# A change to a kernel

A Trainium2 kernel in raw Bass. Each change is traced through the code before it is run; then its result is given, and at the end why.

## The inputs

From the reference program:

~~~python
D_MODEL = 1024
BATCH = 1
SEQ = 128
DEPTH = 2
DEC_BATCH = 1
DEC_SEQ = 512
PAST_LEN = 128
GRID_W = 64
N_HEADS = 8
HEAD_DIM = 64
W_ATT = N_HEADS * HEAD_DIM
NA_ROWS = 8
NA_COLS = 16
NA_SPAN = 2 * NA_COLS
ROPE_BASE = 10000.0
Q_BLOCK = 128
W_CONV = 512
CONV_K = 31
W_POOL = 512
POOL_WINDOWS = (2, 4, 8, 16)
POOL_GROUP = W_POOL // len(POOL_WINDOWS)
W_SGU = 512
SGU_GROUPS = 4
SGU_GROUP_W = W_SGU // SGU_GROUPS
SGU_CHUNK = 128
N_BRANCH = 4
BRANCH_W = 512
N_EXPERTS = 16
EC_CAPACITY = 2
D_EXPERT = 1024
EPS = 1e-6
NEG_INF = -1e30
IN_SIZES = (W_ATT, W_ATT, W_ATT, 2 * W_CONV, W_POOL, W_SGU, W_SGU, N_BRANCH * D_MODEL)
D_IN = sum(IN_SIZES)
IN_SPLITS = tuple(int(s) for s in np.cumsum(IN_SIZES)[:-1])
kernel_name = "hybrid_diffusion_parallel_mixer_step"
_drawn_inputs = setup_inputs
def setup_inputs(seed: int = 0) -> dict:
    key = jax.random.key(seed)
    ks = iter(jax.random.split(key, 40))
    nrm = lambda shape, s: jax.random.normal(next(ks), shape, jnp.float32) * s
    D = D_MODEL
    return {
        'x_prompt': nrm((BATCH, SEQ, D), 1.0),
        'x_sample': nrm((DEC_BATCH, DEC_SEQ, D), 1.0),
        'cache_k': nrm((DEC_BATCH, DEPTH, N_HEADS, PAST_LEN, HEAD_DIM), 1.0),
        'cache_v': nrm((DEC_BATCH, DEPTH, N_HEADS, PAST_LEN, HEAD_DIM), 1.0),
        'c': nrm((DEC_BATCH, D), 1.0),
        'c_ctx': nrm((D,), 1.0),
        'w_ada': nrm((DEPTH, D, 6 * D), 0.5 * D ** -0.5),
        'b_ada': nrm((DEPTH, 6 * D), 0.02),
        'norm1_g': 1.0 + nrm((DEPTH, D), 0.02),
        'w_in': nrm((DEPTH, D, D_IN), D ** -0.5),
        'rpb': nrm((DEPTH, N_HEADS, 2 * NA_ROWS - 1, 2 * NA_COLS - 1), 0.1),
        'conv_w': nrm((DEPTH, CONV_K, W_CONV), CONV_K ** -0.5),
        'conv_b': nrm((DEPTH, W_CONV), 0.02),
        'conv_ln_g': 1.0 + nrm((DEPTH, W_CONV), 0.02),
        'conv_ln_b': nrm((DEPTH, W_CONV), 0.02),
        'pool_w': nrm((DEPTH, len(POOL_WINDOWS), POOL_GROUP, POOL_GROUP), POOL_GROUP ** -0.5),
        'pool_scale': 1.0 + nrm((DEPTH, W_POOL), 0.02),
        'sgu_ln_g': 1.0 + nrm((DEPTH, W_SGU), 0.02),
        'sgu_ln_b': nrm((DEPTH, W_SGU), 0.02),
        'sgu_w': nrm((DEPTH, SGU_GROUPS, SGU_CHUNK, SGU_CHUNK), SGU_CHUNK ** -0.5),
        'sgu_b': 1.0 + nrm((DEPTH, SGU_GROUPS, SGU_CHUNK), 0.02),
        'w_branch': nrm((DEPTH, N_BRANCH, BRANCH_W, D), BRANCH_W ** -0.5),
        'w_out': nrm((DEPTH, D, D), D ** -0.5),
        'norm2_g': 1.0 + nrm((DEPTH, D), 0.02),
        'w_router': nrm((DEPTH, D, N_EXPERTS), D ** -0.5),
        'w1': nrm((DEPTH, N_EXPERTS, D, D_EXPERT), D ** -0.5),
        'w3': nrm((DEPTH, N_EXPERTS, D, D_EXPERT), D ** -0.5),
        'w2': nrm((DEPTH, N_EXPERTS, D_EXPERT, D), D_EXPERT ** -0.5),
        'final_g': 1.0 + nrm((D,), 0.02),
    }
def setup_inputs(seed=0):
    import zlib
    import numpy as np
    out = dict(_drawn_inputs(seed))
    spreads = {}
    factors = {'cache_k': 3.915,
     'cache_v': 3.288,
     'norm1_g': 2.902,
     'rpb': 8.0,
     'conv_b': 7.116,
     'conv_ln_g': 8.0,
     'conv_ln_b': 21.395,
     'pool_scale': 8.0,
     'sgu_ln_g': 8.0,
     'sgu_ln_b': 8.0,
     'sgu_b': 8.0,
     'norm2_g': 6.863,
     'final_g': 7.448}
    for name, (base, spread) in spreads.items():
        noise = np.random.default_rng([zlib.crc32(name.encode()), seed]).standard_normal(out[name].shape)
        drawn = base * np.exp(spread * noise) if base else spread * noise
        out[name] = __import__('jax').numpy.asarray(drawn.astype(out[name].dtype))
    for name, factor in factors.items():
        out[name] = (out[name] * factor).astype(out[name].dtype)
    return out
~~~

## The kernel

This version passes the check below. Parts that the changes do not touch are left out, as marked.

~~~python
from contextlib import ExitStack
import numpy as np
import concourse.bass as bass
# ... lines 4 to 9 stand in the diff
P = 128
LAYERS = 2
D = 1024
KC = D // P
LAT, CTX = 512, 128
TOK = LAT + CTX
HALF = TOK // 2
TT = TOK // P
HEADS, HD = 8, 64
# ... lines 19 to 21 left out
BC = BW // P
# ... lines 23 to 27 left out
PLEN = PPAD + LAT + PPAD + CTX + PPAD
PCTX = PPAD + LAT + PPAD
NE = 16
CAPL, CAPC = 2 * LAT // NE, 2 * CTX // NE
CAP = CAPL + CAPC
HALVES = 2 * NE
# ... lines 34 to 44 left out
ADA_BLOCKS = 12
ADA_EARLY = (4, 4)
# ... lines 47 to 57 left out
HK = KC // 2
# ... lines 59 to 68 left out
EXP_BLOCKS = 6
FIRST_BLOCKS, LOOP_BLOCKS, LAST_BLOCKS = 4, 3 * (HALVES - 2), 2
STAGES = 4
SLOT_OF, FILL_OF, MIX_AT, EXP_AT, BLOCK_AT = [], [], [], [], [{}, {}]
# ... lines 73 to 103 left out
def staged_before(l, n):
# ... lines 105 to 111 stand in the diff
SQ_AT, ADD_AT, NORM_AT = {}, {}, {}
# ... lines 113 to 125 stand in the diff
    v_turned=5, v_tok=5, prob_pad=1, bias_built=24,
    s_done=20, s_ready=40, p_exp=40, p_norm=40, p_turned=40, pt_ready=40, o_done=20, o_ready=8,
    h_sum=4, h_third=1, sum_ready=104, gate_step=182, gate_copy=104, gate_sum=104, gate_sig=32, br_done=8, br_terms=12, br_sums=48, br_step=84, br_copy=48, br_sum=48, br_read=32, br_used=24, out_done=8, ctx_out_done=2, x_mixed=8, xc_mixed=2, ctx_squared=2, ctx_norm_sum=1, ctx_var=1, ctx_root=1, xc_norm=1, hc_act=4, hc_pool=4,
# ... lines 129 to 135 stand in the diff
        out[name] = at
        at += n
    return out, at
PAR, NPAR = _layout([("b_ada", 48), ("g1", KC), ("g2", KC), ("conv_b", BC), ("conv_g", BC),
# ... lines 140 to 148 left out
def step_kernel(nc, a):
    with ExitStack() as ctx:
        def sb(name, n):
            return ctx.enter_context(nc.sbuf_tensor(name, [P, n], F32))
        def sem(name):
            return ctx.enter_context(nc.semaphore(name))
        ring = sb("ring", SLOTS * 4096)
        region_x = sb("region_x", KC * TOK)
        hT = sb("hT", KC * TOK)
        region_m = sb("region_m", KC * TOK)
        region_b = sb("region_b", 3 * BC * TOK + BC * 656)
        region_r = sb("region_r", 7168)
# ... lines 161 to 163 left out
        sig = sb("sig", 2 * TOK)
        rstd = sb("rstd", 656)
# ... lines 166 to 169 left out
        PS = [ctx.enter_context(nc.psum_tensor(f"ps{i}", [P, 2, 512], F32)) for i in range(4)]
# ... lines 171 to 176 left out
        ones, ident, perm = con("ones", P), con("ident", P), con("perm", P)
        cosT, sinT = con("cos", LAT), con("sin", LAT)
        mod3 = mod[:, :].rearrange("p (c g) -> p c g", g=2)
        msc = mscale[:, :].rearrange("p (n k g) -> p n k g", n=2, g=2)
        sq2 = sq[:, :].rearrange("p (b t) -> p b t", b=2)
# ... lines 182 to 192 left out
        mod_next = sig[:, 0:96].rearrange("p (c g) -> p c g", g=2)
        ada_part = small[:, 80:112].rearrange("p (m g c) -> p m g c", m=4, g=4)
        zp = region_r[:, 0:4 * PLEN].rearrange("p (c t) -> p c t", c=BC)
        zp_flat = region_r[:, 0:4 * PLEN]
# ... lines 197 to 213 left out
        BK = BC // 2
# ... lines 215 to 244 left out
        ctx_sq = sig[:, 128:128 + KC * CTX].rearrange("p (k t) -> p k t", k=KC)
        nmax, rsum, rinv = small[:, 0:2], small[:, 2:4], small[:, 4:6]
        stats6 = small[:, 8:38].rearrange("p (t s) -> p t s", t=TT)
        stats2 = small[:, 38:48].rearrange("p (t s) -> p t s", t=TT)
# ... lines 249 to 258 stand in the diff
        HC = 4 * CAP
# ... lines 260 to 266 stand in the diff
        best_at = region_r[0:NE, 1408:1408 + CAP]
# ... lines 268 to 278 stand in the diff
        stage_in = [sem(f"stage_in{i}") for i in range(STAGES)]
        x_in = [sem("x_in0"), sem("x_in1")]
# ... lines 281 to 290 stand in the diff
            pool_d poolw_done pool_ready sgu_norm sgu_mixed sgu_ready turned roped
            v_turned v_tok prob_pad bias_built
            s_done s_ready p_exp p_norm p_turned pt_ready o_done o_ready
            h_sum h_third sum_ready gate_step gate_copy gate_sum gate_sig br_done br_terms br_sums br_step br_copy br_sum br_read br_used out_done ctx_out_done x_mixed xc_mixed ctx_squared ctx_norm_sum ctx_var ctx_root xc_norm hc_act hc_pool
# ... lines 295 to 301 stand in the diff
            n = {}
            def inc(ins, name=own, by=1):
                n[name] = n.get(name, 0) + by
                ins.then_inc(S[name], by)
                return n[name]
            def link(ins, name=own):
                eng.wait_ge(S[name], inc(ins, name))
            return link, inc
        def needs(eng, l):
            def need(name, n):
                eng.wait_ge(S[name], l * PER_LAYER[name] + n)
            return need
        @block.sync
        def _(sp):
# ... lines 316 to 324 left out
            for l in range(LAYERS):
# ... lines 326 to 338 left out
                for n, (name, p) in enumerate(MIX_ORDER[l]):
# ... lines 340 to 346 left out
                    if (l, n) == (0, 0):
                        sp.dma_start(first_block, a["w_conv0"]).then_inc(first_in, 16)
# ... lines 349 to 353 left out
                for n in range(SLOTS):
                    load(EXP_AT[l] + n, expert_block(n))
                need("h2_turned", TT)
                load_stage(SLOTS + 2)
# ... lines 358 to 369 stand in the diff
            sp.wait_ge(stored, 16 * KC)
            sp.wait_ge(kv_stored, 2 * 16 * LAYERS)
        @block.tensor
        def _(pe):
            pending = []
            def mm(*args, **kw):
                ins = pe.matmul(*args, **kw)
                if pending:
                    ins.then_inc(slot_used[pending.pop(0)], 1)
# ... lines 379 to 385 left out
            def columns(split):
                return ((0, 0, HALF), (1, HALF, TOK)) if split == "half" else ((0, 0, LAT), (1, LAT, TOK))
# ... lines 388 to 391 left out
            def norm_sum(key):
                if key[0] == "mix":
                    pe.wait_ge(S["square_used"], ADD_AT[key] + KC - 1)
                    mm(PS[2][:, 0, :], ones, rstd[:, 0:LAT], start=True, stop=True).then_inc(S["norm_sum"], 1)
                    return
                if key[1] == 0:
# ... lines 398 to 412 stand in the diff
                if k >= ACT_CHUNKS and where == "in":
                    pe.wait_ge(S["hc_ready"], (KC - ACT_CHUNKS) * l + k - ACT_CHUNKS + 1)
            def layer(l):
                need = needs(pe, l)
# ... lines 417 to 922 left out
                next_ada(("turn", 1), ("rows", 2), ("turn", 2), ("rows", 3), ("turn", 3))
# ... lines 924 to 931 stand in the diff
                        ins.then_inc(slot_used[pending.pop(0)], 1)
                    return ins
                def turn_rows(g, b=0):
                    if type(g) is int and g < 2:
                        pe.wait_ge(rows_in[0], l * (8 * NE) + 16)
                    else:
                        need("rows_split", g - 1)
                    for k in range(4):
# ... lines 940 to 952 stand in the diff
                        for k in range(KC):
                            for at in range(0, P, WCOLS):
                                z = (m, k, at) == (3, KC - 1, P - WCOLS)
                                ins = (pe.matmul if z else mm)(
# ... lines 957 to 959 left out
                    ins.then_inc(S[done], 1)
                    read(EXP_AT[l] + n)
                def expert_half(i, n, turns, second):
# ... lines 963 to 966 left out
                    if type(i) is not int or i:
                        need("xs_parked", i)
                    turn_rows(i + 2)
                    if type(i) is not int or i:
# ... lines 971 to 977 stand in the diff
                turn_rows(1, 1)
                expert_half(0, 0, 0, False)
# ... lines 980 to 1017 stand in the diff
        @block.scalar
        def _(sc):
# ... lines 1020 to 1022 left out
# ... lines 1023 to 1034 stand in the diff
                sc.activation(ap, ap, ACT.Sqrt).then_inc(S["root_ready"], 1)
            def modulate(l, norm, chunks=range(KC)):
                at = KC * NORM_AT["mix" if norm else "in", l]
                for k in chunks:
# ... lines 1039 to 1043 left out
                    sc.activation(h[:, k, 0:LAT], h[:, k, 0:LAT], ACT.Identity, scale=msc[:, norm, k, 0:1],
                                  bias=mod3[:, 24 * norm + k, 0:1]).then_inc(S["h_ready"], 1)
# ... lines 1046 to 1054 left out
            def layer(l):
# ... lines 1056 to 1073 left out
                def proj_in(q, between=None):
                    a_bank, c_bank, _, d_bank = proj_banks(q)
# ... lines 1076 to 1086 left out
                if l == 0:
# ... lines 1088 to 1093 left out
                    for n in range(4):
# ... lines 1095 to 1098 left out
                        if n == 1:
                            sc.dma_start(params[:, PAR_FIRST:], a["params"][0][:, PAR_FIRST:]).then_inc(S["params_in"], 16)
                            sc.dma_start(consts[:, CON_FIRST:], a["consts"][:, CON_FIRST:]).then_inc(consts_in, 16)
                else:
# ... lines 1103 to 1111 stand in the diff
                    ps = tile_of(name, 2 * (c % 2))
                    if c >= 2:
                        need("conv_in", 2 * (c - 1))
                    for b, t0, t1 in ((0, 0, LAT), (1, LAT, TOK)):
                        sc.activation(sig2[:, c % 2, t0:t1], ps[:, b, 0:t1 - t0], ACT.Sigmoid).then_inc(S["conv_sig"], 1)
                    ada_ps = PS[TILES.index(("ada", 4 + c // 2)) % 3]
                    if c in (1, 2):
# ... lines 1119 to 1125 stand in the diff
                        g, out = 2 * q + m, proj_tile(q, m)
                        sc.activation(zp[:, g, PPAD:PPAD + LAT], out[:, 0:LAT], ACT.Copy).then_inc(S["pool_in"], 1)
                        sc.activation(zp[:, g, PCTX:PCTX + CTX], out[:, LAT:TOK], ACT.Copy).then_inc(S["pool_in"], 1)
# ... lines 1129 to 1155 left out
                def conv_silu(c):
                    need("conv_norm", 2 + c + 1)
                    for t0, at, n in ((0, 0, LAT), (LAT, CCTX, CTX)):
                        last = sc.activation(br_conv[:, c, t0:t0 + n], br_conv[:, c, at:at + n], ACT.Silu,
                                             scale=par("conv_g", BC)[:, c:c + 1],
                                             bias=par("conv_beta", BC)[:, c:c + 1])
                    last.then_inc(S["conv_ready"], 1)
                def pool_out(g):
                    need("poolw_done", g + 1)
                    for b, t0, t1 in ((0, 0, LAT), (1, LAT, TOK)):
                        sc.activation(br_pool[:, g, t0:t1], PS[3][:, b, 0:t1 - t0], ACT.Copy,
                                      scale=par("pool_scale", BC)[:, g:g + 1]).then_inc(S["pool_ready"], 1)
# ... lines 1168 to 1314 left out
                def affinities_in(part):
                    need("aff_turned", part)
                    b, t0, t1 = ((0, 0, LAT), (1, LAT, TOK))[part - 1]
# ... lines 1318 to 1354 left out
                if l + 1 < LAYERS:
                    sc.dma_start(params[:, :], a["params"][l + 1]).then_inc(S["params_in"], 16)
                h_rows_out(2)
                next_ada(("turn", 0))
                exp_affinities(2)
                next_ada(("rows", 1))
                h_rows_out(3)
# ... lines 1362 to 1387 stand in the diff
                        sc.wait_ge(stage_in[at], 16 * (staged_before(l, n) + 1))
# ... lines 1389 to 1400 stand in the diff
        @block.vector
        def _(v):
            link, inc = linker(v, "dve_step")
            def add_square(key, k, n):
                v.wait_ge(S["squared"], SQ_AT[key] + k + 1)
                link(v.tensor_tensor(rstd[:, 0:n], rstd[:, 0:n], sq2[:, k % 2, 0:n], ALU.add), "square_used")
            def inverse_root(key, roots):
                v.wait_ge(S["norm_sum"], NORM_AT[key] + 1)
# ... lines 1409 to 1427 left out
            def modulation(l, norm, g, raw):
                n0, n1 = (0, 4 * ADA_EARLY[l]) if norm == 0 else (4 * ADA_EARLY[l], 48)
                v.wait_ge(S["mod_sum"], ADA_BLOCKS * l + n1 // 4)
                link(v.tensor_tensor(mod3[:, n0:n1, :], raw[:, n0:n1, :],
                                     par("b_ada", 48)[:, n0:n1].unsqueeze(2).broadcast_to([P, n1 - n0, 2]), ALU.add))
                link(v.scalar_tensor_tensor(msc[:, norm], mod3[:, 24 * norm + 8:24 * norm + 16, :], 1.0,
                                            par(g, KC).unsqueeze(2).broadcast_to([P, KC, 2]), ALU.add, ALU.mult),
                     "mod_ready")
            def layer(l):
# ... lines 1437 to 1449 left out
                def sum_tiles(q, step):
                    a_bank, c_bank, b_bank, _ = proj_banks(q)
# ... lines 1452 to 1733 left out
                def top(c, c0, t0, t1, cap):
# ... lines 1735 to 1748 left out
                for c in range(CAPL, CAP, 8):
                    top(c, CAPL, LAT, TOK, CAPC)
# ... lines 1751 to 1767 stand in the diff
                        return
                    at, slot = (n - SLOTS) % STAGES, SLOT_OF[EXP_AT[l] + n]
                    v.wait_ge(stage_in[at], 16 * (staged_before(l, n) + 1))
                    v.wait_ge(slot_used[slot], FILL_OF[EXP_AT[l] + n] + 1)
                    v.tensor_copy(ring[:, slot * 4096:(slot + 1) * 4096], stage[at]).then_inc(slot_loaded[slot], 16)
                v.sem_inc(S["y_copied"], 1)
                for g in range(2):
                    need("rows_turned", g + 1)
                    v.tensor_copy(flat(xs)[:, g * HC:(g + 1) * HC], PS[2][:, g, 0:HC]).then_inc(S["xs_ready"], 1)
                for i in range(HALVES):
                    e, half = divmod(i, 2)
                    need("rows_turned", i + 3)
# ... lines 1780 to 1788 stand in the diff
                        inc(v.tensor_tensor(sil[0], PS[0][:, 1, 0:HC], sil[0], ALU.mult), "b_used")
                    elif e < NE - 1:
                        need("xs_parked", i + 1)
                        v.tensor_copy(flat(xs), xs_next).then_inc(S["xs_ready"], 2)
# ... lines 1793 to 1796 left out
                    if half:
                        link(v.tensor_tensor(flat(act)[:, HC:2 * HC], PS[0][:, 1, 0:HC], sil[1], ALU.mult), "b_used")
                        v.tensor_copy(flat(act)[:, 0:HC], sil[0]).then_inc(S["act_ready"], 2)
                    if i == HALVES - 1:
# ... lines 1801 to 1819 stand in the diff
                layer(l)
            inverse_root(("in", LAYERS), 4 * LAYERS + 1)
            for k in range(KC):
                v.scalar_tensor_tensor(h[:, k, :], x[:, k, :], con("final_g", KC)[:, k:k + 1], rstd[:, 0:TOK],
                                       ALU.mult, ALU.mult).then_inc(out_ready, 1)
        @block.gpsimd
        def _(g):
            link, inc = linker(g, "pool_step")
            def ada_sum(l, n, raw):
                g.wait_ge(S["ada_part_in"], ADA_BLOCKS * l + n + 1)
# ... lines 1830 to 1838 left out
            def modulate_context(l, norm, chunks=range(KC)):
                at = KC * NORM_AT["mix" if norm else "in", l]
                for k in chunks:
# ... lines 1842 to 1845 left out
                    g.tensor_scalar(h[:, k, LAT:TOK], h[:, k, LAT:TOK], msc[:, norm, k, 1:2],
                                    mod3[:, 24 * norm + k, 1:2], ALU.mult, ALU.add).then_inc(S["hc_ready"], 1)
# ... lines 1848 to 1854 stand in the diff
                    ada_sum(l, n, mod3)
# ... lines 1856 to 1860 left out
                g.wait_ge(slot_used[SUM_SLOT], FILL_OF[at_sums] + 1)
# ... lines 1862 to 1892 left out
                def pool_chunk(c):
# ... lines 1894 to 1897 left out
                    for d in range(c + 1):
                        dst = (psum_a, psum_b)[d % 2]
# ... lines 1900 to 1984 left out
                for k in range(4, KC):
                    g.wait_ge(S["mod_ready"], mods(l, 1, k))
                    need("xc_norm", 1)
                    g.tensor_scalar(h[:, k, LAT:TOK], h[:, k, LAT:TOK], msc[:, 1, k, 1:2],
                                    mod3[:, 24 + k, 1:2], ALU.mult, ALU.add).then_inc(S["hc_pool"], 1)
                if l + 1 < LAYERS:
                    for n in range(ADA_EARLY[l + 1]):
# ... lines 1992 to 1998 stand in the diff
                    g.indirect_dma_start(out=xs_rows if e else xs_first, out_offset=None, in_=a["h_tok"],
                                         in_offset=bass.IndirectOffsetOnAxis(ap=slot_row[:, e:e + 1], axis=0))\
                        .then_inc(rows_in[e % 2], 16)
                def split_rows(n):
                    e = min(n, HALVES - 1) // 2
# ... lines 2004 to 2023 stand in the diff
                for i in range(HALVES):
                    n = i + 3
                    if n < HALVES + 2:
# ... lines 2027 to 2040 stand in the diff
    return [(pair, cb) for pair in range(PAIRS) for cb in (0, 1, 2, 3, None)]
# ... lines 2042 to 2049 left out
def _constants():
    half, nf = HD // 2, HD // 4
# ... lines 2052 to 2056 left out
    for part, pos in ((0, tok // GRID_W), (1, tok % GRID_W)):
        ang = (pos[:, None].astype(np.float32) * inv[None, :]).astype(np.float32)
        for s in range(2):
            rows = slice(part * half + s * nf, part * half + (s + 1) * nf)
# ... lines 2061 to 2067 left out
    for var, cb in enumerate((0, 1, 3)):
        col = cb * COLS + qcol
        start = np.clip(col - COLS // 2, 0, GRID_W - COLS)
        key = span_start(cb) + np.arange(32)
# ... lines 2072 to 2092 left out
def kernel(**inputs):
# ... lines 2094 to 2096 left out
    L = LAYERS
    tokens = np.concatenate([i["x_sample"][0], i["x_prompt"][0]], 0)
    w_in = i["w_in"]
    conv = w_in[:, :, 1536:2560].reshape(L, D, 2, BC, P)[:, :, ::-1].transpose(0, 1, 3, 2, 4).reshape(L, D, 1024)
# ... lines 2101 to 2104 left out
    at = {name: n for n, name in enumerate(PHASES)}
    gates = _blocks(w_in[:, :, 4096:], 2 * P).reshape(L, 4, 4, P, 2048)
# ... lines 2107 to 2122 left out
    row = lambda v: np.broadcast_to(v.reshape(L, 1, -1), (L, P, v[0].size))
# ... lines 2124 to 2142 left out
    arrays = {
        "x0": tokens.T.reshape(KC, P, TOK).transpose(1, 0, 2).reshape(P, -1),
        "cond": np.concatenate([np.stack([i["c"][0], i["c_ctx"]], -1).reshape(KC, P, 2).transpose(1, 0, 2)
# ... lines 2146 to 2152 stand in the diff
    arrays = {k: np.ascontiguousarray(v) for k, v in arrays.items()}
    nc = bacc.Bacc("TRN2", target_bir_lowering=False, num_devices=1)
    a = {k: nc.dram_tensor(f"in_{k}", v.shape, F32, kind="ExternalInput").ap() for k, v in arrays.items()}
# ... lines 2156 to 2164 stand in the diff
    r = run(nc, [{f"in_{k}": v for k, v in arrays.items()}], core_ids=[0]).results[0]
    y = r["out_y"].transpose(1, 0, 2).reshape(D, TOK).T
# ... lines 2167 to 2170 left out
~~~

## The check

Each version is built for the chip and then run in the instruction-level simulator with its race detector on. The run must end, and the outputs must be finite and agree with the reference within bounds. A version can fail by a data race, a semaphore race, a deadlock, NaN or inf, wrong values, a read of memory that it has not written, or a refusal by the build. The simulator fills memory that was never written with NaN and refuses most reads of bytes that still belong to an earlier tile.

## Change 1, to the kernel above

~~~diff
--- before.py
+++ after.py
@@ -4,6 +4,7 @@
 from concourse import mybir
 F32 = mybir.dt.float32
 U32 = mybir.dt.uint32
+I32 = mybir.dt.int32
 ALU = mybir.AluOpType
 ACT = mybir.ActivationFunctionType
 AX = mybir.AxisListType.X
@@ -105,7 +106,6 @@
     return l * -(-(EXP_BLOCKS * NE - SLOTS - (n - SLOTS) % STAGES) // STAGES) + (n - SLOTS) // STAGES
 def blocks_of(i):
     return [2 * i, 2 * i + 1, None] if i < 2 else [FIRST_BLOCKS + 3 * (i - 2) + b for b in range(3)]
-TAIL = [("A", k) for k in range(4)] + [("B", k) for k in range(4)] + [("AB", k) for k in range(4, KC)]
 def mods(l, norm, k):
     return k // 2 + 1 if (l, norm) == (0, 0) else 4 + 2 * l + norm
 SQUARES = [("in", 0), ("conv", 0), ("mix", 0), ("in", 1), ("conv", 1), ("mix", 1), ("in", 2)]
@@ -113,13 +113,14 @@
 _sq = _add = _norm = 0
 for _key in SQUARES:
     SQ_AT[_key], ADD_AT[_key] = _sq, _add
-    _sq += BC if _key[0] == "conv" else KC
-    _add += 3 if _key[0] == "conv" else 2 if _key[0] == "in" and _key[1] else KC - 1
+    _later = _key[0] == "in" and _key[1]
+    _sq += 0 if _later else BC if _key[0] == "conv" else KC
+    _add += 0 if _later else 3 if _key[0] == "conv" else KC - 1
     if _key[0] != "conv":
         NORM_AT[_key] = _norm
         _norm += 1
 PER_LAYER = dict(
-    x_stored=16, x_back=16, params_in=16, cache_in=32, ffn_zeroed=32, pads_zero=1,
+    x_stored=16, x_back=16, params_in=16, cache_in=32, pads_zero=1,
     tile_done=13, conv_sig=8, conv_in=8, pool_in=8, u_ready=4, zv_ready=5, q_in=8, k_in=8, v_in=8,
     conv_summed=1, conv_mean=1, conv_centred=8, conv_var=1, conv_norm=6, conv_ready=4,
     pool_d=4, poolw_done=4, pool_ready=8, sgu_norm=5, sgu_mixed=4, sgu_ready=4, turned=8, roped=8,
@@ -129,7 +130,7 @@
     logits=2, logit_rows=2, logit_turned=2, logit_sub=2, aff_exp=2, aff_ready=2, aff_turned=2, aff_copied=2,
     best_found=1, best_turned=1, slot_ready=1, h2_turned=5, h2_tok=5, h2_stored=80,
     rows_turned=34, rows_split=32, xs_parked=32, xs_ready=32, a_done=32, b_done=32, b_used=32, sil_ready=32, act_ready=32,
-    y_done=32, y_copied=33, y_turned=33, y_scaled=34, ffn_in0=16, ffn_in1=16, ffn_turned=12, ffn_added=24, half_added=3)
+    gates_wide=3, gates_in=3, index_ready=1, y_done=32, y_copied=33, y_scaled=32, y_added=15, x_ready=2, sq_act=4, sq_dve=4, sq_sum=2)
 def _layout(parts):
     at, out = 0, {}
     for name, n in parts:
@@ -249,10 +250,8 @@
         vroot = small[:, 48:53]
         merged = region_x[:, :].rearrange("p (k t) -> p k t", k=KC)
         h_tok = region_x[:, :].rearrange("p (t d) -> p t d", t=TT)
-        ffn_tok = h_tok
         xs_half = [region_b[0:CAP, b * 512:(b + 1) * 512] for b in range(2)]
         xs_first, xs_rows = region_b[0:CAP, 0:D], region_r[0:CAP, 640:640 + D]
-        y_tok = region_b[0:CAP, D:2 * D]
         affT = region_r[0:NE, 1664:2304]
         stage = [region_b[:, 2048:6144], region_b[:, 6144:10240], hT[:, 0:4096], region_x[:, 0:4096]]
         xs = region_r[:, 0:KC * CAP].rearrange("p (k c) -> p k c", k=KC)
@@ -260,7 +259,12 @@
         sil = [region_r[:, 3200 + b * HC:3200 + (b + 1) * HC] for b in range(2)]
         xs_next = region_r[:, 3840:3840 + KC * CAP]
         act = region_r[:, 4608:4608 + KC * CAP].rearrange("p (f c) -> p f c", f=KC)
-        yT = region_r[:, 5632:5632 + HC].rearrange("p (k c) -> p k c", k=4)
+        y_gated = [region_r[:, 1664:2304].rearrange("p (k c) -> p k c", k=KC),
+                   region_r[:, 2560:3200].rearrange("p (k c) -> p k c", k=KC)]
+        token_gates = region_b[:, 1024:1664].rearrange("p (k c) -> p k c", k=KC)
+        gates_wide = [hT[:, 4096:4576], hT[:, 4608:5088], region_x[:, 4096:4416]]
+        x_sq = region_x[:, :].rearrange("p (k t) -> p k t", k=KC)
+        index = rstd[0:NE, 176:256].bitcast(I32)
         logit_flat = region_r[:, 2560:3200]
         affW = region_r[0:NE, 640:1280]
         best = region_r[0:NE, 1280:1280 + CAP]
@@ -268,11 +272,7 @@
         aff = rstd[:, 0:80].rearrange("p (t e) -> p t e", t=TT)
         best_raw = region_r[0:NE, 1536:1536 + CAP].bitcast(U32)
         slot_gate = rstd[0:CAP, 80:80 + NE]
-        slot_half = rstd[0:CAP, 112:112 + 2 * NE].bitcast(U32)
         slot_row = rstd[0:CAP, 144:144 + NE].bitcast(U32)
-        last_at = rstd[0:CAP, 160:161]
-        token_no, place = region_r[0:CAP, 2560:3200], region_r[0:CAP, 1664:2304]
-        half_sum = sig[:, TOK:2 * TOK]
         rt_max, rt_sum = small[:, 56:61], small[:, 61:66]
         slot_loaded = [sem(f"slot_loaded{i}") for i in range(SLOTS)]
         slot_used = [sem(f"slot_used{i}") for i in range(SLOTS)]
@@ -281,10 +281,9 @@
         start_in, mod_in, consts_in, first_in = sem("start_in"), sem("mod_in"), sem("consts_in"), sem("first_in")
         cond_in, cond_ready = sem("cond_in"), sem("cond_ready")
         stored, kv_stored, bias_in = sem("stored"), sem("kv_stored"), sem("bias_in")
-        place_in, place_ready = sem("place_in"), sem("place_ready")
-        rows_in, rows_added = [sem("rows_in0"), sem("rows_in1")], [sem("rows_added0"), sem("rows_added1")]
+        rows_in = [sem("rows_in0"), sem("rows_in1")]
         out_ready = sem("out_ready")
-        names = """x_stored x_back params_in cache_in ffn_zeroed dve_step pool_step
+        names = """x_stored x_back params_in cache_in dve_step pool_step
             squared square_used norm_sum var_ready root_ready xr_ready h_ready hc_ready ada_rows ada_row_in ada_turned ada_part_in ada_half mod_sum mod_ready
             tile_done conv_sig conv_in pool_in u_ready zv_ready q_in k_in v_in
             pads_zero conv_summed conv_mean conv_centred conv_var conv_norm conv_ready
@@ -295,7 +294,7 @@
             logits logit_rows logit_turned logit_sub aff_exp aff_ready aff_turned aff_copied
             best_found best_turned slot_ready h2_turned h2_tok h2_stored
             rows_turned rows_split xs_parked xs_ready a_done b_done b_used sil_ready act_ready
-            y_done y_copied y_turned y_scaled ffn_in0 ffn_in1 ffn_turned ffn_added half_added""".split()
+            gates_wide gates_in index_ready y_done y_copied y_scaled y_added x_ready sq_act sq_dve sq_sum""".split()
         S = {n: sem(n) for n in names}
         block = ctx.enter_context(nc.Block())
         def linker(eng, own):
@@ -358,12 +357,6 @@
                 need("h2_stored", 16 * TT)
                 for n in range(SLOTS + 3, EXP_BLOCKS * NE):
                     load_stage(n)
-                last = EXP_AT[l] + EXP_BLOCKS * NE - 2
-                sp.wait_ge(slot_loaded[SLOT_OF[last]], 16 * (FILL_OF[last] + 1))
-                for half, each in enumerate((16 * (NE - 1), 16)):
-                    sp.wait_ge(rows_added[half], (l + 1) * each)
-                    sp.dma_start(ffn_tok[:, :, half * 512:(half + 1) * 512], a["ffn"][:, :, half * 512:(half + 1) * 512])\
-                        .then_inc(S[f"ffn_in{half}"], 16)
             for k in range(KC):
                 sp.wait_ge(out_ready, k + 1)
                 sp.dma_start(a["y"][:, k, :], h[:, k, :]).then_inc(stored, 16)
@@ -398,15 +391,12 @@
                     pe.wait_ge(S["square_used"], ADD_AT[key] + KC - 1)
                     over_partitions(PS[2], rstd, columns("half"), S["norm_sum"])
                     return
-                pe.wait_ge(S["half_added"], 3 * key[1])
-                for b, t0, t1 in columns("half"):
-                    pe.matmul(PS[1][:, b, 0:t1 - t0], ones, rstd[:, t0:t1], start=True, stop=False)
-                pe.wait_ge(S["square_used"], ADD_AT[key] + 2)
-                for b, t0, t1 in columns("half"):
-                    pe.matmul(PS[1][:, b, 0:t1 - t0], ones, half_sum[:, t0:t1], start=False, stop=False)
-                pe.wait_ge(S["squared"], SQ_AT[key] + KC)
-                for b, t0, t1 in columns("half"):
-                    last = pe.matmul(PS[1][:, b, 0:t1 - t0], ones, sq2[:, 1, t0:t1], start=False, stop=True)
+                need = needs(pe, key[1] - 1)
+                for step, (name, n, k) in enumerate((("sq_sum", 1, 4), ("sq_act", 3, 2), ("sq_sum", 2, 5), ("sq_act", 4, 3),
+                                                     ("sq_dve", 3, 6), ("sq_dve", 4, 7))):
+                    need(name, n)
+                    for b, t0, t1 in columns("half"):
+                        last = (pe.matmul if step else mm)(PS[1][:, b, 0:t1 - t0], ones, x_sq[:, k, t0:t1], start=step == 0, stop=step == 5)
                 last.then_inc(S["norm_sum"], 1)
             def h_chunk(where, l, k):
                 pe.wait_ge(S["h_ready"], KC * NORM_AT[where, l] + k + 1)
@@ -924,8 +914,17 @@
                 need("best_found", 1)
                 pe.transpose(PS[3][0:CAP, 0, 0:NE], best, ident[0:NE, 0:NE])
                 pe.transpose(PS[3][0:CAP, 0, NE:2 * NE], best_at, ident[0:NE, 0:NE]).then_inc(S["best_turned"], 1)
+                need("slot_ready", 1)
+                if l + 1 < LAYERS:
+                    pe.wait_ge(S["ada_part_in"], ADA_BLOCKS * (l + 1) + ADA_EARLY[l + 1])
+                for part, (ps, n) in enumerate(((PS[1][:, 1, :], 6), (PS[3][:, 0, :], 6), (PS[3][:, 1, :], 4))):
+                    for e in range(n):
+                        last = pe.matmul(ps[:, e * CAP:(e + 1) * CAP],
+                                         slot_gate[:, 6 * part + e:6 * part + e + 1].broadcast_to([CAP, P]),
+                                         ident[0:CAP, 0:CAP], start=True, stop=True)
+                    last.then_inc(S["gates_wide"], 1)
                 a_ps, b_ps = PS[0][:, 0, 0:HC], PS[0][:, 1, 0:HC]
-                y_ps, yt_ps = PS[1][:, 0, 0:HC], PS[3][:, 0, :]
+                y_ps = PS[1][:, 0, 0:HC]
                 def turn(*args):
                     ins = pe.transpose(*args)
                     if pending:
@@ -940,13 +939,6 @@
                         last = (pe.transpose if k == 3 else turn)(
                             PS[2][:, b, k * CAP:(k + 1) * CAP], xs_half[b][:, k * P:(k + 1) * P], ident[0:CAP, 0:CAP])
                     last.then_inc(S["rows_turned"], 1)
-                def turn_y(j):
-                    need("y_copied", j + 2)
-                    need("y_scaled", j + 2)
-                    for k in range(4):
-                        last = (pe.transpose if k == 3 else turn)(
-                            yt_ps[0:CAP, k * P:(k + 1) * P], yT[:, k, :], ident)
-                    last.then_inc(S["y_turned"], 1)
                 def expert_block(n, turns, ps, moving, done):
                     w = weights(EXP_AT[l] + n, turns)
                     for m in range(4):
@@ -971,7 +963,7 @@
                         need("b_used", i)
                     expert_block(n + 1, turns, b_ps, xs, "b_done")
                     if second:
-                        turn_y(i - 3)
+                        need("y_copied", i - 1)
                         need("act_ready", i - 1)
                         expert_block(n + 2, turns, y_ps, act, "y_done")
                 turn_rows(0, 0)
@@ -980,38 +972,12 @@
                 expert_half(1, 2, 0, False)
                 with pe.Fori(2, HALVES) as i:
                     expert_half(i, FIRST_BLOCKS, i - 2, True)
-                def tail(step):
-                    kind, k = TAIL[step]
-                    ps = PS[step % 2 * 2]
-                    if step >= 2:
-                        need("ffn_added", 2 * (step - 1))
-                    elif step:
-                        need("xs_parked", HALVES)
-                    else:
-                        need("b_used", HALVES)
-                    if "B" in kind:
-                        need("y_scaled", HALVES + 1 + k // 4)
-                        chunk = y_tok[:, k * P:(k + 1) * P]
-                        pe.wait_ge(place_ready, l + 1)
-                        for b, t0, t1 in columns("group"):
-                            last = pe.matmul(ps[:, b, 0:t1 - t0], chunk, place[:, t0:t1], start=True, stop=kind == "B")
-                    if "A" in kind:
-                        need(f"ffn_in{k // 4}", 16)
-                        for t in range(TT):
-                            out, rows = ps[:, t // 4, (t % 4) * P:(t % 4 + 1) * P], ffn_tok[:, t, k * P:(k + 1) * P]
-                            last = pe.transpose(out, rows, ident) if kind == "A" else \
-                                pe.matmul(out, rows, ident, start=False, stop=t >= 3)
-                    last.then_inc(S["ffn_turned"], 1)
                 for b in range(LAST_BLOCKS):
-                    turn_y(HALVES - 3 + b)
+                    need("y_copied", HALVES - 1 + b)
                     need("act_ready", HALVES)
                     expert_block(FIRST_BLOCKS + LOOP_BLOCKS + b, 0, y_ps, act, "y_done")
-                for step in range(len(TAIL)):
-                    if step == 2:
-                        turn_y(HALVES - 1)
-                    tail(step)
+                norm_sum(("in", l + 1))
                 assert not pending
-                norm_sum(("in", l + 1))
             pe.wait_ge(cond_ready, 1)
             for l in range(LAYERS):
                 layer(l)
@@ -1023,12 +989,9 @@
             sc.wait_ge(cond_in, 16)
             sc.activation(cond[:, :], cond[:, :], ACT.Silu).then_inc(cond_ready, 1)
             def square(key, k, src, n):
-                halves = key[0] == "in" and key[1]
-                if halves and k in (3, 5):
-                    sc.wait_ge(S["half_added"], 3 * (key[1] - 1) + (1 if k == 3 else 3))
-                elif k >= 7 if halves else k >= 3:
-                    sc.wait_ge(S["square_used"], ADD_AT[key] + (1 if halves else k - 2))
-                dst = half_sum[:, 0:n] if halves and k == 4 else sq2[:, k % 2, 0:n] if k else rstd[:, 0:n]
+                if k >= 3:
+                    sc.wait_ge(S["square_used"], ADD_AT[key] + k - 2)
+                dst = sq2[:, k % 2, 0:n] if k else rstd[:, 0:n]
                 sc.activation(dst, src, ACT.Square).then_inc(S["squared"], 1)
             def root(var, ap):
                 sc.wait_ge(S["var_ready"], var)
@@ -1103,9 +1066,6 @@
                     modulate(l, 0)
                 sc.dma_start(a["x_store"], region_m[:, :]).then_inc(S["x_stored"], 16)
                 need("pads_zero", 1)
-                for half in range(2):
-                    sc.dma_start(a["ffn"][:, :, half * 512:(half + 1) * 512], zp_flat[:, 0:2560].rearrange("p (t d) -> p t d", t=TT))\
-                        .then_inc(S["ffn_zeroed"], 16)
                 need("params_in", 16)
                 for c in range(BC):
                     name = f"conv{c // 2}"
@@ -1119,7 +1079,6 @@
                         ada_rows_beside(name, ada_ps)
                     if c in (1, 3):
                         ada_parts_beside(name, ada_ps)
-                need("ffn_zeroed", 32)
                 for q in (0, 1):
                     proj_in(q, (lambda: ada_parts_beside("pool", PS[2])) if q % 2 else None)
                     for m in range(2):
@@ -1362,26 +1321,16 @@
                 affinities_in(2)
                 h_rows_out(4)
                 next_ada(("turn", 1), ("rows", 2), ("turn", 2), ("rows", 3), ("turn", 3))
-                need("logit_turned", 2)
-                sc.dma_start(token_no, a["token_no"]).then_inc(place_in, 16)
-                def scale_y(j):
-                    e, half = divmod(j, 2)
-                    need("y_turned", j + 2)
-                    if (e, half) == (NE - 1, 1):
-                        sc.wait_ge(rows_added[1], 16 * (l + 1))
-                    elif e:
-                        sc.wait_ge(rows_added[0], l * (16 * (NE - 1)) + 16 * e)
-                    sc.activation(y_tok[:, half * 512:(half + 1) * 512], PS[3][0:CAP, 0, :], ACT.Copy,
-                                  scale=slot_gate[:, e:e + 1]).then_inc(S["y_scaled"], 1)
-                need("slot_ready", 1)
-                sc.sem_inc(S["y_scaled"], 2)
+                for part, (ps, n) in enumerate(((PS[1][:, 1, :], 6), (PS[3][:, 0, :], 6), (PS[3][:, 1, :], 4))):
+                    need("gates_wide", part + 1)
+                    if part == 2:
+                        need("h2_stored", 16 * TT)
+                    sc.activation(gates_wide[part][:, 0:n * CAP], ps[:, 0:n * CAP], ACT.Copy).then_inc(S["gates_in"], 1)
                 for i in range(HALVES):
                     need("a_done", i + 1)
                     if i >= 2:
                         need("act_ready", i // 2 * 2)
                     sc.activation(sil[i % 2], PS[0][:, 0, 0:HC], ACT.Silu).then_inc(S["sil_ready"], 1)
-                    if i >= 3:
-                        scale_y(i - 3)
                     n = (blocks_of(i)[2] or 0) + SLOTS
                     if SLOTS < n < EXP_BLOCKS * NE:
                         at, slot = (n - SLOTS) % STAGES, SLOT_OF[EXP_AT[l] + n]
@@ -1389,12 +1338,9 @@
                         sc.wait_ge(slot_used[slot], FILL_OF[EXP_AT[l] + n] + 1)
                         sc.activation(ring[:, slot * 4096:(slot + 1) * 4096], stage[at], ACT.Copy)\
                             .then_inc(slot_loaded[slot], 16)
-                for j in range(HALVES - 3, HALVES):
-                    scale_y(j)
-                need("y_scaled", HALVES + 2)
-                for k in range(KC):
-                    need("ffn_added", 2 * (k + 5))
-                    square(("in", l + 1), k, x[:, k, :], TOK)
+                need("x_ready", 2)
+                for k in range(4):
+                    sc.activation(x_sq[:, k, :], x[:, k, :], ACT.Square).then_inc(S["sq_act"], 1)
                 root(3 * l + 4, rstd[:, 0:TOK])
             for l in range(LAYERS):
                 layer(l)
@@ -1751,17 +1697,27 @@
                 link(v.tensor_copy(best_at[:, 0:CAPL], best_raw[:, 0:CAPL]))
                 link(v.tensor_scalar(best_at[:, CAPL:CAP], best_raw[:, CAPL:CAP], float(LAT), None, ALU.add), "best_found")
                 need("best_turned", 1)
-                for half in range(2):
-                    link(v.tensor_scalar(slot_half.rearrange("p (e b) -> p e b", b=2)[:, :, half],
-                                         PS[3][0:CAP, 0, NE:2 * NE], 2.0, float(half), ALU.mult, ALU.add))
                 link(v.tensor_copy(slot_row, PS[3][0:CAP, 0, NE:2 * NE]))
-                v.tensor_copy(last_at, PS[3][0:CAP, 0, 2 * NE - 1:2 * NE])
                 link(v.tensor_copy(slot_gate, PS[3][0:CAP, 0, 0:NE]), "slot_ready")
                 flat = lambda t: t.rearrange("p k c -> p (k c)")
+                link(v.tensor_copy(index, best_at), "index_ready")
+                for g, (c0, c1) in enumerate(((0, CAPL), (CAPL, CAP))):
+                    link(v.tensor_copy(token_gates[:, :, c0:c1],
+                                       mod3[:, 40:48, g:g + 1].broadcast_to([P, KC, c1 - c0])))
                 def copy_y(j):
+                    e, half = divmod(j, 2)
+                    rows = slice(4 * half, 4 * half + 4)
                     need("y_done", j + 1)
-                    need("y_turned", j + 1)
-                    v.tensor_copy(flat(yT), PS[1][:, 0, 0:HC]).then_inc(S["y_copied"], 1)
+                    if j == 0:
+                        need("gates_in", 3)
+                    if e >= 2:
+                        need("y_added", e - 1)
+                    gates = gates_wide[e // 6][:, e % 6 * CAP:(e % 6 + 1) * CAP]
+                    v.tensor_tensor(y_gated[e % 2][:, rows, :], PS[1][:, 0, 0:HC].rearrange("p (k c) -> p k c", k=4),
+                                    gates.unsqueeze(1).broadcast_to([P, 4, CAP]), ALU.mult).then_inc(S["y_copied"], 1)
+                    need("y_copied", j + 2)
+                    v.tensor_tensor(y_gated[e % 2][:, rows, :], y_gated[e % 2][:, rows, :], token_gates[:, rows, :],
+                                    ALU.mult).then_inc(S["y_scaled"], 1)
                 def to_ring(m):
                     n = m + SLOTS
                     if n >= EXP_BLOCKS * NE:
@@ -1780,9 +1736,6 @@
                     v.tensor_copy(xs_next[:, half * HC:(half + 1) * HC], PS[2][:, 0, 0:HC]).then_inc(S["xs_parked"], 1)
                     w1, w3, w2 = blocks_of(i)
                     to_ring(w1)
-                    if i == 3:
-                        v.wait_ge(place_in, 16 * (l + 1))
-                        v.tensor_scalar(place, token_no, last_at, None, ALU.is_equal).then_inc(place_ready, 1)
                     need("b_done", i + 1)
                     need("sil_ready", i + 1)
                     if half == 0:
@@ -1801,19 +1754,21 @@
                         to_ring(w3)
                 copy_y(HALVES - 2)
                 copy_y(HALVES - 1)
-                def add_later_square(k):
-                    v.wait_ge(S["squared"], SQ_AT["in", l + 1] + k + 1)
-                    link(v.tensor_tensor(half_sum, half_sum, sq2[:, k % 2, 0:TOK], ALU.add), "square_used")
-                for step, (kind, k) in enumerate(TAIL):
-                    need("ffn_turned", step + 1)
-                    for g, (b, t0, t1) in enumerate(((0, 0, LAT), (1, LAT, TOK))):
-                        link(v.scalar_tensor_tensor(x[:, k, t0:t1], PS[step % 2 * 2][:, b, 0:t1 - t0],
-                                                    mod3[:, 40 + k, g:g + 1], x[:, k, t0:t1], ALU.mult, ALU.add), "ffn_added")
-                    if step == 7 and l + 1 < LAYERS:
-                        v.wait_ge(S["params_in"], 16 * (l + 2))
-                        modulation(l + 1, 0, "g1", mod_next)
-                    if k >= 6:
-                        add_later_square(k - 1)
+                need("y_scaled", HALVES)
+                need("y_added", NE - 1)
+                add_slots(nc, v, mybir.EngineType.DVE, index, NE - 1, x, y_gated, CAP // 2, CAP).then_inc(S["x_ready"], 1)
+                if l + 1 < LAYERS:
+                    v.wait_ge(S["params_in"], 16 * (l + 2))
+                    modulation(l + 1, 0, "g1", mod_next)
+                need("x_ready", 2)
+                for k in (4, 5):
+                    v.tensor_tensor(x_sq[:, k, :], x[:, k, :], x[:, k, :], ALU.mult).then_inc(S["sq_dve"], 1)
+                need("sq_dve", 2)
+                for k in (4, 5):
+                    need("sq_act", k - 3)
+                    v.tensor_tensor(x_sq[:, k, :], x_sq[:, k, :], x_sq[:, k - 4, :], ALU.add).then_inc(S["sq_sum"], 1)
+                for k in (6, 7):
+                    v.tensor_tensor(x_sq[:, k, :], x[:, k, :], x[:, k, :], ALU.mult).then_inc(S["sq_dve"], 1)
                 if l + 1 < LAYERS:
                     normalise(("in", l + 1), 4 * l + 5)
             for l in range(LAYERS):
@@ -1848,7 +1803,7 @@
             def layer(l):
                 need = needs(g, l)
                 if l:
-                    g.wait_ge(S["ffn_turned"], l * PER_LAYER["ffn_turned"])
+                    g.wait_ge(S["x_ready"], l * PER_LAYER["x_ready"])
                 link(g.memset(ypad, 0.0))
                 g.memset(zp, 0.0).then_inc(S["pads_zero"], 1)
                 for n in range(ADA_EARLY[0] if l == 0 else 0):
@@ -1992,7 +1947,7 @@
                         ada_sum(l + 1, n, mod_next)
                 need("slot_ready", 1)
                 need("h2_stored", 16 * TT)
-                need("ffn_zeroed", 32)
+                need("index_ready", 1)
                 def fetch_rows(e):
                     if e > 1:
                         need("rows_split", 2 * e - 2)
@@ -2004,20 +1959,13 @@
                     g.wait_ge(rows_in[e % 2], l * (8 * NE) + 16 * (e // 2 + 1))
                     need("rows_turned", n if n > 2 else 1)
                     g.tensor_copy(xs_half[0], xs_rows[:, n % 2 * 512:(n % 2 + 1) * 512]).then_inc(S["rows_split"], 1)
-                def add_rows(j):
-                    e, half = divmod(j, 2)
-                    if e < NE - 2:
-                        if half:
-                            need("y_scaled", j + 3)
-                            g.indirect_dma_start(out=a["ffn_tok"], in_=y_tok, in_offset=None, compute_op=ALU.add,
-                                                 out_offset=bass.IndirectOffsetOnAxis(ap=slot_row[:, e:e + 1], axis=0))\
-                                .then_inc(rows_added[0], 16)
-                        return
-                    need("y_scaled", j + 3)
-                    g.indirect_dma_start(out=a["ffn_rows"], in_=y_tok[:, half * 512:(half + 1) * 512], in_offset=None,
-                                         compute_op=ALU.add,
-                                         out_offset=bass.IndirectOffsetOnAxis(ap=slot_half[:, j:j + 1], axis=0))\
-                        .then_inc(rows_added[half], 16)
+                def add_rows(e):
+                    need("y_scaled", 2 * e + 2)
+                    if e:
+                        need("y_added", e)
+                    last = e == NE - 1
+                    ins = add_slots(nc, g, mybir.EngineType.Pool, index, e, x, y_gated, 0, CAP // 2 if last else CAP)
+                    ins.then_inc(S["x_ready" if last else "y_added"], 1)
                 fetch_rows(0)
                 fetch_rows(1)
                 split_rows(2)
@@ -2027,14 +1975,20 @@
                         split_rows(n)
                         if n % 2 and n // 2 + 1 < NE:
                             fetch_rows(n // 2 + 1)
-                    if i >= 3:
-                        add_rows(i - 3)
-                add_rows(HALVES - 3)
-                for k in range(1, 4):
-                    g.wait_ge(S["squared"], SQ_AT["in", l + 1] + k + 1)
-                    link(g.tensor_tensor(rstd[:, 0:TOK], rstd[:, 0:TOK], sq2[:, k % 2, 0:TOK], ALU.add), "half_added")
+                    if i >= 3 and i % 2:
+                        add_rows((i - 3) // 2)
+                add_rows(NE - 1)
             for l in range(LAYERS):
                 layer(l)
+def add_slots(nc, eng, which, index, e, x, y_gated, c0, c1):
+    for c in range(c0, c1, 8):
+        _, at = nc.values_load_multi_w_load_instructions(
+            index[e:e + 1, c:c + 8], engines=(which,), min_val=0, max_val=TOK - 1,
+            skip_runtime_bounds_check_because="top-k places are columns of a row of TOK")
+        for n in range(8):
+            token = x[:, :, bass.ds(at[n], 1)]
+            last = eng.tensor_tensor(token, token, y_gated[e % 2][:, :, c + n:c + n + 1], ALU.add)
+    return last
 def span_start(cb):
     return min(max(cb * COLS - COLS // 2, 0), GRID_W - 2 * COLS)
 def attention_units():
@@ -2146,7 +2100,6 @@
                                 .reshape(P, -1), np.zeros((P, 30), np.float32)], 1),
         "consts": consts, "params": params, "bias": bias,
         "w_conv0": weight_block(0, "conv0", 0), "w_mix0": w_mix[0], "w_mix1": w_mix[1], "w_ada": w_ada, "w_pair": w_pair, "w_exp": w_exp, "w_first": w_first, "w_last": w_last,
-        "token_no": np.broadcast_to(np.arange(TOK, dtype=np.float32), (CAP, TOK)),
         "ck": i["cache_k"][0].reshape(L, PAIRS, 2, P, HD).transpose(0, 2, 4, 1, 3).reshape(L, P, PAIRS, P),
         "cv": i["cache_v"][0].transpose(0, 2, 1, 3).reshape(L, P, BW),
     }
@@ -2156,9 +2109,6 @@
     a["x_store"] = nc.dram_tensor("x_store", (P, KC * TOK), F32, kind="Internal").ap()
     a["h_rows"] = nc.dram_tensor("h_rows", (2 * TOK, D // 2), F32, kind="Internal").ap()
     a["h_tok"] = a["h_rows"].rearrange("(t b) d -> t (b d)", b=2)
-    a["ffn_rows"] = nc.dram_tensor("ffn_rows", (2 * TOK, D // 2), F32, kind="Internal").ap()
-    a["ffn_tok"] = a["ffn_rows"].rearrange("(t b) d -> t (b d)", b=2)
-    a["ffn"] = a["ffn_rows"].rearrange("(t p b) d -> p t (b d)", p=P, b=2)
     for name, shape in (("y", (P, KC, TOK)), ("new_k", (L, P, PAIRS, CTX)), ("new_v", (L, CTX, BW))):
         a[name] = nc.dram_tensor(f"out_{name}", shape, F32, kind="ExternalOutput").ap()
     step_kernel(nc, a)
~~~

### Trace

1. Hunks in order.
 - `I32` added, `TAIL` dropped; `SQ_AT`/`ADD_AT` give the later "in" keys zero squares and adds. `PER_LAYER` drops the ffn counts and sets gates_wide 3, gates_in 3, index_ready 1, y_copied 33, y_scaled 32, y_added 15, x_ready 2, sq_act 4, sq_dve 4, sq_sum 2.
 - Views: `y_gated` (region_r 1664:2304, 2560:3200), `token_gates` (region_b 1024:1664), `gates_wide` (hT 4096:4576, hT 4608:5088, region_x 4096:4416), `x_sq` (region_x), `index` (rstd 176:256, 16 rows).
 - SP: the wait on the last but one ring fill, the rows_added waits and the ffn loads go.
 - PE: new `norm_sum`, new gate matmuls into PS[1][:,1] and PS[3]; `turn_y` and `tail` go.
 - ACT: ffn zeroing and `scale_y` go; gate copies and four squares come.
 - DVE: `index`, `token_gates`, a gated `copy_y`, half of the last expert's adds, four squares.
 - Pool: register-addressed adds into x replace scatter DMAs; three adds into rstd go. Host: token_no and ffn DRAM go.

2. Gate matmuls. Stationary `slot_gate[:, e:e+1].broadcast_to([CAP, P])` is 80×128, moving `ident[0:CAP, 0:CAP]` is 80×80, so out[p, j] = gate[j] on all 128 partitions. Six outputs fill 480 fp32 of a 512 bank; the last part fills 320. Each is one matmul with start=True; by the Trainium skill's page on PSUM, that clears bits and not data, so packed neighbours survive. Experts 6·part+e run over 0..15.

3. Who last held those banks? PS[3][:,0] held the best transposes; DVE's last read carries "slot_ready", which PE waits for. For l=0 the wait is ada_part_in 12·1+ADA_EARLY[1]=16, all early blocks of layer 1. For l=1 there is no ada work. Could ACT's `h_rows_out(4)` still read PS[1][:,1] in layer 1? Its bank is in lines left out. The printed code does not settle it.

4. Gate copies. hT 4096:5120 held h; the gate matmuls come after PE's h2 turns in PE order, and ACT writes after gates_wide. region_x 4096:4416 is h_tok tile 4, still a DMA source: `if part == 2: need("h2_stored", 16 * TT)` is 80 = 5·16, all its stores. Stage 2 ends at hT 4096 and stage 3 at region_x 4096, so refills miss the gates. `copy_y(0)` needs gates_in 3, before any gate read.

5. `index`: DVE casts `best_at` (region_r 1408:1488) after slot_ready. xs_rows is region_r 640:1664, so could Pool's fetch of expert 1 overwrite best_at first? Pool has `need("index_ready", 1)` before `fetch_rows(0)`. rstd 176:256 lies clear of aff (0:80), slot_gate (80:96), slot_row (144:160). Closed.

6. `token_gates` against xs_first/xs_half (0:1024) and stage 0 (2048 on): no overlap. mod3[:,40:48,g:g+1] broadcasts to [P,8,64] and [P,8,16]; each copy is linked. The later modulation of norm 0 writes mod3[:,0:16] only.

7. `copy_y`. y_copied starts at 1 by sem_inc; after the first multiply of j it is j+2, exactly its in-place wait. PE's y block j at i=j+2 waits y_copied i-1=j+1: copy j-1 done. First trip i=2: wait 1, met by sem_inc. The last blocks need 31 and 32, for j=30 and 31. Total 33. The first multiply has one PSUM input and one SBUF input, legal for VectorE.
 y_gated overlaps affT and logit_flat, both finished before best_found or PE's later work; it misses xs 0:640, xs_rows up to 1664, sil from 3200.

8. Buffer turn of y_gated: expert e≥2 waits y_added e-1. For e=2 that is 1: expert 0's adds done. For e=15 it is 14: expert 13 done. Pool adds e at i=2e+3, thus e=0 at i=3 and e=14 at i=31, then e=15 after the loop. y_scaled 2e+2 is 2 for e=0 and 32 for e=15.
 Cycle? At i=3 Pool has split n=6; PE's i=3 turn of rows 5 needs split 4, so the y block of j=1 can run and DVE can scale it. A later case, i=17: Pool split 20 already and waits y_scaled 16 (j=15, PE's trip 17, split 18). No cycle.

9. Pool adds: `x[:, :, bass.ds(at[n], 1)]` is [P,8,1], step 640, matching y_gated's [P,8,1]; all SBUF, so Pool may do it. Consecutive adds of one expert touch different tokens if the top-k places differ: latent 0..511 and context 512..639. Across experts a token can repeat; `need("y_added", e)` orders Pool after its own previous expert. Each add keeps its own partitions, so no Q7 core reads another's output.

10. Last expert: Pool takes columns 0:40, DVE 40:80, both groups of 8 exactly (5 each). Both wait y_added 15 and y_scaled 32. Do they share x bytes? Only if tokens repeat within one expert; top-k places are distinct. Each increments x_ready once, and every reader waits for 2, needing both.

11. Squares. ACT writes x_sq 0..3, DVE 4..7. DVE waits sq_dve 2 before adding chunk 0 to 4 and 1 to 5 (sq_act 1, 2). PE reads 4 (sq_sum 1), 2 (sq_act 3), 5 (sq_sum 2), 3 (sq_act 4), 6 and 7 (sq_dve 3, 4). Every chunk counts once; start only at step 0, stop at step 5. x_sq[6] covers 3840:4480, over gates_wide[2]; its last reader is copy_y(31)'s first multiply on DVE, which DVE's own `need("y_copied", j + 2)` there has waited for. Stage 3 reads finish before the last two y blocks (j=30 and 31), hence before x_ready.
 PS[1] was read by copy_y(31) on DVE, which precedes sq_sum 1.

12. PE pending list: `turn_y` used to carry slot_used increments. Now the next block's first `mm` pops. The final block's entry is popped by norm_sum's first `mm`, and `last` belongs to step 5, so no double increment. `assert not pending` follows and holds.

13. Removed SP tail: SP may run ahead into layer 1 earlier. Its ring loads have waits in lines left out; printed text does not decide it.

14. Pool's next-layer memsets wait x_ready 2·l. That implies y_scaled 32, so PE has finished reading act and xs, and both engines finished y_gated. zp in region_r is safe. ypad's place is not printed; were it in region_x, x_sq would still be live. Unsettled.

15. Counters: with zero later squares, no `squared` or `square_used` increment remains for those keys, and conv 1 starts at the matching offsets. rstd is rewritten by inverse_root after norm_sum, behind x_ready, so the index loads of both engines are done.

16. Builder: index rows start at partition e for register loads; the Trainium skill does not say whether that is limited. fp32 stationary with step 0 has no stated ban.

17. No fault was found. The riskiest new access is the last expert's x update from Pool and DVE at once, closed by distinct top-k places and `need("x_ready", 2)`. The remaining doubt is an ordering in lines left out (ypad, SP running ahead, the h_rows_out(4) bank), which would be a data race. The forecast is a pass.

Verdict before the run: it passes the check (chance of passing: 66 in 100).

### Result

The version passed the check. It also gave the right result on a Trainium2 chip.

## Why change 1 passed

A near version failed with a data race:

~~~text
RaceCondition: Single-core race (core 0)
READ(region_r) without proper synchronization with prior op WRITE(region_r) which is DVE instruction #811, but this READ is only synchronized with DVE instructions through #806.
Prior Instruction I-11719 : DVE TensorTensor wait:S[gates_in]>=3 out=[dt.float32@region_r_set+1664:[[7168, 128], [1, 320]]] in=[dt.float32@ps1_set:[[1024, 128], [1, 320]], dt.float32@hT_set+4096:[[5120, 128], [0, 4], [1, 80]]] op=AluOpType.mult  update:S[y_copied]++1
[cut]
~~~

From that version to this one:

~~~diff
--- before.py
+++ after.py
@@ -1714,6 +1714,7 @@
                         need("y_added", e - 1)
                     gates = gates_wide[e // 6][:, e % 6 * CAP:(e % 6 + 1) * CAP]
-                    link(v.tensor_tensor(y_gated[e % 2][:, rows, :], PS[1][:, 0, 0:HC].rearrange("p (k c) -> p k c", k=4),
-                                         gates.unsqueeze(1).broadcast_to([P, 4, CAP]), ALU.mult), "y_copied")
+                    v.tensor_tensor(y_gated[e % 2][:, rows, :], PS[1][:, 0, 0:HC].rearrange("p (k c) -> p k c", k=4),
+                                    gates.unsqueeze(1).broadcast_to([P, 4, CAP]), ALU.mult).then_inc(S["y_copied"], 1)
+                    need("y_copied", j + 2)
                     v.tensor_tensor(y_gated[e % 2][:, rows, :], y_gated[e % 2][:, rows, :], token_gates[:, rows, :],
                                     ALU.mult).then_inc(S["y_scaled"], 1)
@@ -1762,5 +1763,6 @@
                 need("x_ready", 2)
                 for k in (4, 5):
-                    link(v.tensor_tensor(x_sq[:, k, :], x[:, k, :], x[:, k, :], ALU.mult), "sq_dve")
+                    v.tensor_tensor(x_sq[:, k, :], x[:, k, :], x[:, k, :], ALU.mult).then_inc(S["sq_dve"], 1)
+                need("sq_dve", 2)
                 for k in (4, 5):
                     need("sq_act", k - 3)
~~~

The easiest place to break is `copy_y`. It writes `y_gated` by a gated multiply and then multiplies it in place by `token_gates`, both on VectorE. The Trainium skill's VectorE page says that the drain makes no same-engine read-after-write safe, so a semaphore wait is needed.

`need("y_copied", j + 2)` supplies it. `v.sem_inc(S["y_copied"], 1)` starts each layer at 1 without passing through `linker`. After the first multiply of half j the layer's count is therefore j+2.

The near version used `link(..., "y_copied")`. `linker` counts only its own increments, so in layer 0 half j waited for j+1, a value that the preset and earlier halves had already given. The message names the write: `wait:S[gates_in]>=3` is layer 0, j=0, with `region_r_set+1664` as output. The read is cut; it is likely the in-place multiply. The code's counts and the message decide this.

The `sq_dve` hunk cures the same miscount. Chunks 6 and 7 increment by plain `then_inc`. In layer 1 `link` would thus wait for 3 and 4 on a base of 4 (not run). `need("sq_dve", 2)` waits for 6 there.

The trace in hindsight. Step 7 decided it: the preset of 1 makes the first multiply of j reach j+2, "exactly its in-place wait". Step 11 checked the matching `sq_dve` 2. Step 17 instead ranked the shared x update of Pool and DVE as riskiest; the near version broke at the wait that step 7 had closed.

Steps 3, 13 and 14 rested on left-out lines: the bank of `h_rows_out(4)`, SP running ahead, and the place of ypad. Step 4 also took the order of the h2 turns from left-out lines. The pass shows no race from these in the simulator. Step 16's doubt about register loads from row e and the stride-0 operand is settled by the build and the right result on the chip.

To carry over. Where a helper derives its wait from its own count of increments, look for increments of that semaphore made outside it (a preset `sem_inc`, a plain `then_inc`). Then recount the value that the wait before a dependent VectorE read must reach, in each layer.
